# Retimed prefetches in the branch and output phases: residual tiles, third-branch gates and reloads of the mixed activations

A Trainium2 kernel in Tile, reviewed for correctness before it was run.

## The reference

~~~python
import jax, jax.numpy as jnp
from jax import lax
import numpy as np
D_MODEL = 2048
BATCH = 1
SEQ = 512
DEPTH = 1
HEAD_DIM = 64
A_Q_HEADS = 12
A_KV_HEADS = 4
A_GROUP = A_Q_HEADS // A_KV_HEADS
WINDOW = 128
BLOCK = 128
B_HEADS = 12
C_HEADS = 4
C_HEAD_DIM = 128
MEM_TOKENS = 256
N_BRANCHES = 3
A_WIDTH = A_Q_HEADS * HEAD_DIM
A_KV_WIDTH = A_KV_HEADS * HEAD_DIM
B_WIDTH = B_HEADS * HEAD_DIM
C_WIDTH = C_HEADS * C_HEAD_DIM
EPS = 1e-6
NEG = -1e30
IN_SIZES = (A_WIDTH, A_KV_WIDTH, A_KV_WIDTH, A_WIDTH,
            B_WIDTH, B_WIDTH, B_WIDTH, B_WIDTH, B_HEADS,
            C_WIDTH, C_WIDTH,
            N_BRANCHES * D_MODEL)
IN_WIDTH = sum(IN_SIZES)
IN_OFFSETS = tuple(int(o) for o in np.cumsum(IN_SIZES)[:-1])
kernel_name = "hybrid_swa_fox_memory_gated_block"
def rms_norm(x, gain):
    x32 = x.astype(jnp.float32)
    y = x32 * lax.rsqrt(jnp.mean(x32 * x32, axis=-1, keepdims=True) + EPS)
    return (y * gain.astype(jnp.float32)).astype(x.dtype)
def alibi_slopes(n_heads):
    h = jnp.arange(1, n_heads + 1, dtype=jnp.float32)
    return jnp.exp2(-8.0 * h / n_heads)
def sliding_window_attention(q, k, v, q_gain, k_gain, sinks):
    b, s, _, d = q.shape
    nb = s // BLOCK
    q = rms_norm(q, q_gain).astype(jnp.float32)
    k = rms_norm(k, k_gain).astype(jnp.float32)
    v = v.astype(jnp.float32)
    qb = q.reshape(b, nb, BLOCK, A_KV_HEADS, A_GROUP, d)
    pad = jnp.zeros((b, BLOCK, A_KV_HEADS, d), jnp.float32)
    kp = jnp.concatenate([pad, k], axis=1).reshape(b, nb + 1, BLOCK, A_KV_HEADS, d)
    vp = jnp.concatenate([pad, v], axis=1).reshape(b, nb + 1, BLOCK, A_KV_HEADS, d)
    kb = jnp.concatenate([kp[:, :-1], kp[:, 1:]], axis=2)
    vb = jnp.concatenate([vp[:, :-1], vp[:, 1:]], axis=2)
    scores = jnp.einsum('bnqkgd,bnskd->bnkgqs', qb, kb) * (d ** -0.5)
    qi = jnp.arange(BLOCK)[:, None]
    kj = jnp.arange(2 * BLOCK)[None, :]
    rel = qi + BLOCK - kj
    key_pos = jnp.arange(nb)[:, None, None] * BLOCK - BLOCK + kj[None]
    valid = (rel >= 0) & (rel < WINDOW) & (key_pos >= 0)
    slopes = alibi_slopes(A_Q_HEADS).reshape(A_KV_HEADS, A_GROUP)
    bias = -slopes[:, :, None, None] * rel.astype(jnp.float32)
    scores = jnp.where(valid[None, :, None, None], scores + bias[None, None], NEG)
    sink = sinks.astype(jnp.float32).reshape(A_KV_HEADS, A_GROUP)[None, None, :, :, None, None]
    m = jnp.maximum(jnp.max(scores, axis=-1, keepdims=True), sink)
    p = jnp.exp(scores - m)
    denom = jnp.sum(p, axis=-1, keepdims=True) + jnp.exp(sink - m)
    out = jnp.einsum('bnkgqs,bnskd->bnqkgd', p / denom, vb)
    return out.reshape(b, s, A_Q_HEADS * d)
def forgetting_attention(q, k, v, f_logit, q_gain, k_gain):
    b, s, h, d = q.shape
    nb = s // BLOCK
    q = rms_norm(q, q_gain).astype(jnp.float32)
    k = rms_norm(k, k_gain).astype(jnp.float32)
    v = v.astype(jnp.float32)
    log_f = jax.nn.log_sigmoid(f_logit.astype(jnp.float32))
    c = jnp.cumsum(log_f, axis=1).transpose(0, 2, 1)
    q_blocks = q.reshape(b, nb, BLOCK, h, d).transpose(1, 0, 2, 3, 4)
    cq_blocks = c.reshape(b, h, nb, BLOCK).transpose(2, 0, 1, 3)
    key_pos = jnp.arange(s)
    scale = d ** -0.5
    def block_fn(args):
        qb, cqb, n = args
        sc = jnp.einsum('bqhd,bshd->bhqs', qb, k) * scale + cqb[..., None] - c[:, :, None, :]
        qpos = n * BLOCK + jnp.arange(BLOCK)
        mask = key_pos[None, :] <= qpos[:, None]
        sc = jnp.where(mask[None, None], sc, NEG)
        p = jax.nn.softmax(sc, axis=-1)
        return jnp.einsum('bhqs,bshd->bqhd', p, v)
    out = lax.map(block_fn, (q_blocks, cq_blocks, jnp.arange(nb)))
    return out.transpose(1, 0, 2, 3, 4).reshape(b, s, h * d)
def memory_attention(q, mk, mv, q_gain, k_gain):
    b, s, h, d = q.shape
    q = rms_norm(q, q_gain).astype(jnp.float32)
    mk = rms_norm(mk, k_gain).astype(jnp.float32)
    sc = jnp.einsum('bthd,bmhd->bhtm', q, mk) * (d ** -0.5)
    p = jax.nn.softmax(sc, axis=-1)
    out = jnp.einsum('bhtm,bmhd->bthd', p, mv.astype(jnp.float32))
    return out.reshape(b, s, h * d)
def hybrid_layer(x, mem, norm_gain, mem_norm_gain, w_in, b_forget,
                 q_gain_a, k_gain_a, sinks_a, q_gain_b, k_gain_b, q_gain_c, k_gain_c,
                 w_mem_kv, w_branch_a, w_branch_b, w_branch_c, w_out):
    b, s, _ = x.shape
    hn = rms_norm(x, norm_gain)
    proj = hn @ w_in
    (qa, ka, va, za, qb, kb, vb, zb, fb, qc, zc, gate_logits) = jnp.split(proj, IN_OFFSETS, axis=-1)
    ya = sliding_window_attention(qa.reshape(b, s, A_Q_HEADS, HEAD_DIM),
                                  ka.reshape(b, s, A_KV_HEADS, HEAD_DIM),
                                  va.reshape(b, s, A_KV_HEADS, HEAD_DIM),
                                  q_gain_a, k_gain_a, sinks_a).astype(x.dtype)
    ua = (ya * jax.nn.silu(za)) @ w_branch_a
    yb = forgetting_attention(qb.reshape(b, s, B_HEADS, HEAD_DIM),
                              kb.reshape(b, s, B_HEADS, HEAD_DIM),
                              vb.reshape(b, s, B_HEADS, HEAD_DIM),
                              fb + b_forget, q_gain_b, k_gain_b).astype(x.dtype)
    ub = (yb * jax.nn.silu(zb)) @ w_branch_b
    mkv = rms_norm(mem, mem_norm_gain) @ w_mem_kv
    mk, mv = jnp.split(mkv, 2, axis=-1)
    mlen = mem.shape[1]
    yc = memory_attention(qc.reshape(b, s, C_HEADS, C_HEAD_DIM),
                          mk.reshape(b, mlen, C_HEADS, C_HEAD_DIM),
                          mv.reshape(b, mlen, C_HEADS, C_HEAD_DIM),
                          q_gain_c, k_gain_c).astype(x.dtype)
    uc = (yc * jax.nn.silu(zc)) @ w_branch_c
    g = jax.nn.sigmoid(gate_logits.reshape(b, s, N_BRANCHES, D_MODEL))
    y = g[:, :, 0] * ua + g[:, :, 1] * ub + g[:, :, 2] * uc
    return x + y @ w_out
def setup_inputs(seed: int = 0) -> dict:
    key = jax.random.key(seed)
    ks = jax.random.split(key, 20)
    f32 = jnp.float32
    nrm = lambda k, shape: jax.random.normal(k, shape, f32)
    return {
        "x": nrm(ks[0], (BATCH, SEQ, D_MODEL)),
        "mem": nrm(ks[1], (BATCH, MEM_TOKENS, D_MODEL)),
        "norm_gain": 1.0 + 0.02 * nrm(ks[2], (DEPTH, D_MODEL)),
        "mem_norm_gain": 1.0 + 0.02 * nrm(ks[3], (DEPTH, D_MODEL)),
        "w_in": nrm(ks[4], (DEPTH, D_MODEL, IN_WIDTH)) * D_MODEL ** -0.5,
        "b_forget": 3.0 + 0.5 * nrm(ks[5], (DEPTH, B_HEADS)),
        "q_gain_a": 1.0 + 0.02 * nrm(ks[6], (DEPTH, HEAD_DIM)),
        "k_gain_a": 1.0 + 0.02 * nrm(ks[7], (DEPTH, HEAD_DIM)),
        "sinks_a": 0.5 * nrm(ks[8], (DEPTH, A_Q_HEADS)),
        "q_gain_b": 1.0 + 0.02 * nrm(ks[9], (DEPTH, HEAD_DIM)),
        "k_gain_b": 1.0 + 0.02 * nrm(ks[10], (DEPTH, HEAD_DIM)),
        "q_gain_c": 1.0 + 0.02 * nrm(ks[11], (DEPTH, C_HEAD_DIM)),
        "k_gain_c": 1.0 + 0.02 * nrm(ks[12], (DEPTH, C_HEAD_DIM)),
        "w_mem_kv": nrm(ks[13], (DEPTH, D_MODEL, 2 * C_WIDTH)) * D_MODEL ** -0.5,
        "w_branch_a": nrm(ks[14], (DEPTH, A_WIDTH, D_MODEL)) * A_WIDTH ** -0.5,
        "w_branch_b": nrm(ks[15], (DEPTH, B_WIDTH, D_MODEL)) * B_WIDTH ** -0.5,
        "w_branch_c": nrm(ks[16], (DEPTH, C_WIDTH, D_MODEL)) * C_WIDTH ** -0.5,
        "w_out": nrm(ks[17], (DEPTH, D_MODEL, D_MODEL)) * D_MODEL ** -0.5,
    }
def reference(x, mem, norm_gain, mem_norm_gain, w_in, b_forget,
              q_gain_a, k_gain_a, sinks_a, q_gain_b, k_gain_b, q_gain_c, k_gain_c,
              w_mem_kv, w_branch_a, w_branch_b, w_branch_c, w_out):
    for layer in range(DEPTH):
        x = hybrid_layer(x, mem, norm_gain[layer], mem_norm_gain[layer], w_in[layer], b_forget[layer],
                         q_gain_a[layer], k_gain_a[layer], sinks_a[layer],
                         q_gain_b[layer], k_gain_b[layer], q_gain_c[layer], k_gain_c[layer],
                         w_mem_kv[layer], w_branch_a[layer], w_branch_b[layer], w_branch_c[layer],
                         w_out[layer])
    return x
_drawn_inputs = setup_inputs
def setup_inputs(seed=0):
    import zlib
    import numpy as np
    out = dict(_drawn_inputs(seed))
    spreads = {}
    factors = {'norm_gain': 8.0,
     'mem_norm_gain': 8.0,
     'b_forget': 2.972,
     'q_gain_a': 8.0,
     'k_gain_a': 8.0,
     'sinks_a': 200.0,
     'q_gain_b': 8.0,
     'k_gain_b': 8.0,
     'q_gain_c': 8.0,
     'k_gain_c': 8.0}
    for name, (base, spread) in spreads.items():
        noise = np.random.default_rng([zlib.crc32(name.encode()), seed]).standard_normal(out[name].shape)
        drawn = base * np.exp(spread * noise) if base else spread * noise
        out[name] = __import__('jax').numpy.asarray(drawn.astype(out[name].dtype))
    for name, factor in factors.items():
        out[name] = (out[name] * factor).astype(out[name].dtype)
    return out
~~~

## The kernel before

This version passed the check below.

Parts that the change does not touch are left out, as marked.

~~~python
import heapq
import itertools
from contextlib import ExitStack
import numpy as np
import concourse.bass as bass
import concourse.tile as tile
from concourse import mybir
from concourse._compat import with_exitstack
from concourse.masks import make_identity
F32 = mybir.dt.float32
F32R = mybir.dt.float32r
U16 = mybir.dt.uint16
AF = mybir.ActivationFunctionType
ALU = mybir.AluOpType
AX = mybir.AxisListType
PSUM = bass.MemoryType.PSUM
P = 128
D = 2048
S = 512
M = 256
KT = D // P
NT = S // P
EPS = 1e-6
NEG = -1e30
QA, KA, VA, ZA = 0, 768, 1024, 1280
QB, KB, VB, ZB, FB = 2048, 2816, 3584, 4352, 5120
QC, ZC, GATE = 5132, 5644, 6156
UK = 2
BOFF = (0, 512, 1024, 896)
BASES_B = ((15, 24, 35.5, 46, 54, 70.5), (15, 24, 34.5, 47, 58, 71.5))
BASES_A = (12, 19, 23.5, 37.5, 43, 48.5, 52, 69.5, 73.5, 78.5, 83, 89)
BASES_C = (11.5, 19, 26.5, 34)
STEPS_B = (-11, -8, -4, -2, 0, 1, 1.5, 2.5, 3, 5, 12, 12.5, 14, 15.5)
STEPS_A = (-6, -5, 0, -1.5, 6.5, 8, 11, -4)
STEPS_C = (-7, -5, 0.5, 1, 6.5, 8, 11)
@with_exitstack
def tile_hybrid_block(ctx, tc, xT, x, memT, mem, ng, mng, w_in, b_forget, gqa, gka, sinks, gqb, gkb, gqc, gkc,
# ... lines 38 to 40 left out
    cp = ctx.enter_context(tc.tile_pool(name="cp", bufs=1))
    yp = ctx.enter_context(tc.tile_pool(name="yp", bufs=1))
    wp = ctx.enter_context(tc.tile_pool(name="wp", bufs=2))
    ps = ctx.enter_context(tc.tile_pool(name="ps", bufs=2, space=PSUM))
    TAGS = ("b0", "b1", "b2", "b3")
    def f32(ap):
        return ap.bitcast(F32)
    cp.tile([P, 96], F32, name="lead")
    ident = cp.tile([P, P], F32, name="ident")
    make_identity(nc, ident)
    ah = [cp.tile([P, UK, S], F32R, name=f"ah{i}", tag=f"ah{i}") for i in range(KT // UK)]
    al = [cp.tile([P, UK, S], F32R, name=f"al{i}", tag=f"al{i}") for i in range(KT // UK)]
    def place(n, name, dtype=F32):
        return yp.tile([P, 2, S], dtype, tag=f"ys{n}", name=name)
# ... lines 55 to 59 left out
    rstdb = cp.tile([P, S], F32, name="rstdb")
    relt = cp.tile([P, 256], F32, name="relt")
    ngt = cp.tile([P, KT], F32, name="ngt")
    mngt = cp.tile([P, KT], F32, name="mngt")
    ac.dma_start(out=ngt, in_=ng)
    gains = {}
    mhalf = cp.tile([P, 8], F32, name="mhalf")
    po.memset(mhalf, -0.5)
    ac.activation(relt[:, :8], mhalf, AF.Exp)
    def late_constants():
        def gain(name, g, d):
            t = cp.tile([P, 1], F32, name=f"g_{name}")
            for o in range(0, P, d):
                sy.dma_start(out=t[o:o + d, :], in_=g)
            if name[0] == "q":
                t2 = cp.tile([P, 1], F32, name=f"gs_{name}")
# ... lines 76 to 86 left out
    nsink = cp.tile([P, 12], F32, name="nsink")
    bfor = cp.tile([P, 12], F32, name="bfor")
    rstds = cp.tile([P, 16], F32, name="rstds")
    rstd, rstd2, mrstd = rstds[:, 0:NT], rstds[:, NT:2 * NT], rstds[:, 2 * NT:2 * NT + 2]
    cq = cp.tile([P, NT, 12], F32, name="cq")
    cdram = nc.dram_tensor("c_rows", (12, S), F32, kind="Internal").ap()
    ysd = {n: nc.dram_tensor(f"ys_{n}", (k * P, S), F32, kind="Internal").ap() for n, k in (("A", 6), ("B", 6), ("C", 4))}
    gdr = [nc.dram_tensor(f"gates_{i}", (S, D), F32, kind="Internal").ap() for i in range(3)]
    yad = nc.dram_tensor("y_alpha", (D // 2, 1024), F32, kind="Internal").ap()
    xad = nc.dram_tensor("x_alpha", (D // 2, 1024), F32, kind="Internal").ap()
    xbd = nc.dram_tensor("x_beta", (D // 2, 768), F32, kind="Internal").ap()
# ... lines 98 to 137 left out
    def w_tile(which, dtype=F32R):
        return wp.tile([P, 2, 512], dtype, tag=f"w{which}", name=f"w{which}{cnt[0]}")
# ... lines 140 to 165 left out
    def bank(i, name):
        return ps.tile([P, 512], F32, tag=TAGS[i], name=name)
    class Stream:
# ... lines 169 to 178 left out
        def fetch(self, i):
            while self.fetched <= min(i, len(self.units) - 1):
                name, segs, kind, act, evac, pre, u, nu, banks = self.units[self.fetched]
                self.raw[self.fetched] = weights(u * P if kind == "mem" else u * UK * P, segs, kind != "mem")
                self.fetched += 1
        def load(self, i):
            while self.next_load <= min(i, len(self.units) - 1):
                j = self.next_load
                name, segs, kind, act, evac, pre, u, nu, banks = self.units[j]
                if pre is not None and kind != "mem":
                    pre(u)
                if j == 0:
# ... lines 191 to 198 left out
        def run(self, i):
            self.load(i + 1)
            if i >= 8:
                self.fetch(i + 2)
            name, segs, kind, act, evac, pre, u, nu, banks = self.units[i]
            ws = self.loaded.pop(i)
            xh, xl = act(u)
            last = u == nu - 1
            if kind == "mem":
                work = [(2 * c + t, c, 0, t) for c in range(2) for t in range(2)]
            elif last:
                work = [(b, k, k, b) for b in range(4) for k in range(UK)]
            else:
                work = [(b, k, k, b) for k in range(UK) for b in range(4)]
            todo = {}
            for b, w, k, t in work:
                todo[b] = todo.get(b, 0) + 3
                if u == 0 and b not in banks:
                    banks[b] = bank(2 + b // 2, f"{name}_{b}")
            fresh = set(banks) if u == 0 else set()
# ... lines 219 to 232 left out
            for ops in seqs:
                for b, pb, a, m in ops:
                    todo[b] -= 1
                    pe.matmul(pb, a, m, start=b in fresh, stop=last and not todo[b])
                    fresh.discard(b)
                    done += 1
                    if last and not todo[b]:
                        evac(b, banks[b])
                    if done % 3 == 0:
# ... lines 242 to 245 left out
    tok = tc.tile_pool(name="tok", bufs=1)
    tokp = tok.__enter__()
    early = tc.tile_pool(name="early", bufs=1)
# ... lines 249 to 254 left out
    def first_unit(segs):
        (w, c0, n), = segs
        raw, h, l = w_tile("a", F32), w_tile("b"), w_tile("c")
        t = earlyp.tile([P, UK, S], F32, tag="xraw", bufs=3, name="xraw0")
        res = []
        for k in range(UK):
            sy.dma_start(out=t[:, k, :], in_=xT[k * P:(k + 1) * P, :])
            sy.dma_start(out=raw[:, k, :n], in_=w[k * P:(k + 1) * P, c0:c0 + n])
        for k in range(UK):
# ... lines 264 to 267 left out
            low()
            res.append((hi, lo, n))
        return res
    def load_x(u):
        if u == 0:
            return
        t = earlyp.tile([P, UK, S], F32, tag="xraw", bufs=3, name=f"xraw{u}")
# ... lines 275 to 277 left out
    def square_sums(src, t, c, ss):
        r = earlyp.tile([P, 1024], F32, tag="xtok", bufs=4, name=f"xt{t}{c}")
        sy.dma_start(out=r, in_=src[t * P:(t + 1) * P, c * 1024:(c + 1) * 1024])
        later(6, lambda: ac.activation(r, r, AF.Square, accum_out=ss[:, t, c:c + 1]))
    def root(ss, out_ap, n):
        v = earlyp.tile([P, n], F32, name=f"v_{n}")
# ... lines 284 to 286 left out
    def x_norm(t0):
        ss = earlyp.tile([P, NT, 2], F32, name="ss_x")
# ... lines 289 to 293 left out
    def x_rows():
        bb = earlyp.tile([P, NT, P], F32, name="rstd_cols")
# ... lines 296 to 302 left out
    def mem_norm(t0):
        ss = earlyp.tile([P, 2, 2], F32, name="ss_m")
# ... lines 305 to 307 left out
    def qk_tile(name, tag, n, bufs):
        return tokp.tile([P, NT, n], F32, tag=tag, bufs=bufs, name=name)
    def normalise(t, nh, hd, name, wait, bare=None):
        n = nh * hd
        r = cp.tile([P, 3, 8], F32, tag="nr", bufs=4, name=f"nr_{name}")
        ss, v, rs = (r[:, i, :nh] for i in range(3))
        tv = t.rearrange("p (h d) -> p h d", d=hd)
        def square():
            j = tokp.tile([P, 512], F32, tag="sc", bufs=2, name=f"sq_{name}")
# ... lines 317 to 330 left out
    def evac_qk(key, tag, n, hd, bufs, scale=rstd, nt=NT, after=None, wait=0.5):
        nh = n // hd
        state = {}
        def f(b, pb, c0=0):
            if after is not None:
                after(b, pb)
            if b == 0:
                state["t"] = tokp.tile([P, nt, n], F32, tag=tag, bufs=bufs, name=f"t_{key}")
# ... lines 339 to 347 left out
    def evac_v(key, nh):
        state = {}
        def f(b, pb, c0=0):
            if b == 0:
                state["v"] = tokp.tile([P, NT, nh, P], F32R, tag="V", bufs=1, name=f"V_{key}")
# ... lines 353 to 361 left out
    fl = cp.tile([P, NT, 12], F32, name="fl")
# ... lines 363 to 367 left out
    def forget():
        def T(n):
            return earlyp.tile([P, NT * 12], F32, name=f"f_{n}")
# ... lines 371 to 389 left out
    def forget_rows(lfv):
# ... lines 391 to 395 left out
        rows = earlyp.tile([12, S], F32, name="f_rows")
        ve.tensor_copy(rows, tp[:12, :])
        zero = earlyp.tile([12, S], F32, name="f_zero")
        po.memset(zero, 0.0)
        cr = earlyp.tile([12, S], F32, name="f_cum")
# ... lines 401 to 424 left out
    def q_stack(tb, half, g, name, n=S):
        q = at.p.tile([P, S], F32R, tag="Q", bufs=3, name=name)
# ... lines 427 to 431 left out
    def k_stack(tb, half, g, name):
        kh = at.p.tile([P, S], F32R, tag="KH", bufs=3, name=name)
# ... lines 434 to 447 left out
    def pv_out(av, dst, half, name):
        def copy():
            tmp = tokp.tile([P, 512], F32, tag="sc", bufs=2, name=name)
# ... lines 451 to 463 left out
    def head_B(h, kv):
        s = {}
        def s1(i):
            q, kh, kl, v, hv, cb = kv()
            if i == 0:
                s["p"] = at.p.tile([P, 1280], F32, tag="P", bufs=2, name=f"pB{h}")
                s["den"] = cp.tile([P, 16], F32, tag="den", bufs=2, name=f"denB{h}")
            p, den = s["p"], s["den"]
            o = (0, 128, 384, 768)[i]
            n = (i + 1) * P
            bi = s["b", i]
            sb = sbank(f"sB{h}_{i}")
            scores(sb[:, :n], q, kh, kl, i, slice(0, n))
            pi = p[:, o:o + n]
            nm = den[:, 8 + i:9 + i]
            ve.tensor_tensor_reduce(out=pi, in0=sb[:, :n], in1=bi[:, :n], scale=-1.0, scalar=3.0e38,
                                    op0=ALU.add, op1=ALU.min, accum_out=nm)
            release("bias")
            later(0.5, lambda: ac.activation(pi, pi, AF.Exp, bias=nm, scale=-1.0, accum_out=den[:, i:i + 1]))
            later(2, lambda: scaled(pi, den, i, ve))
        def sb(i):
            n = (i + 1) * P
            bi = at.p.tile([P, S], F32, tag="bias", bufs=2, name=f"biB{h}_{i}")
            po.tensor_scalar(bi[:, :n], kv()[5][:, :n], -1.0, cq[:, i, h:h + 1], op0=ALU.mult, op1=ALU.add)
            po.affine_select(out=bi[:, i * P:n], in_=bi[:, i * P:n], pattern=[[-1, P]], compare_op=ALU.is_ge,
                             fill=NEG, base=0, channel_multiplier=1)
            s["b", i] = bi
        def s2(g):
            p = s["p"]
            if g == 0:
                s["hi"] = at.p.tile([P, 1280], F32R, tag="PH", bufs=1, name=f"phB{h}")
                s["lo"] = at.p.tile([P, 1280], F32R, tag="PL", bufs=1, name=f"plB{h}")
# ... lines 496 to 504 left out
        def s3():
            q, kh, kl, v, hv, cb = kv()
            av = avbank(f"avB{h}")
            for j in range(NT):
                n = S - j * P
                for w, t in enumerate((s["hi"], s["lo"])):
                    pe.matmul(av[:, j * P:], v[:, j, hv, :], t[:, BOFF[j]:BOFF[j] + n],
                              start=(j == 0 and w == 0), stop=(j == NT - 1 and w == 1))
            pv_out(av, ysv("B", h // 2)[(h % 2) * 64:(h % 2) * 64 + 64, :], h % 2, f"avsB{h}")
        def done():
# ... lines 515 to 523 left out
    def head_A(h, kv):
        s = {}
        def sb():
            bi = s["bi"] = at.p.tile([P, S], F32, tag="bias", bufs=2, name=f"biA{h}")
            po.tensor_scalar(bi[:, :256], relt, -float(slopes[h]), None, op0=ALU.mult)
        def s1(pr):
            q, kh, kl, v, hv = kv()
            if pr == 0:
                p = at.p.tile([P, 1280], F32, tag="P", bufs=2, name=f"pA{h}")
                s["den"] = cp.tile([P, 16], F32, tag="den", bufs=2, name=f"denA{h}")
                s["p"] = p[:, :1028].rearrange("p (i k) -> p i k", k=257)
                ve.tensor_copy(s["p"][:, :, 256:257], nsink[:, h:h + 1].unsqueeze(1).to_broadcast([P, NT, 1]))
            bi, den, pv = s["bi"], s["den"], s["p"]
            sb = sbank(f"sA{h}_{pr}").rearrange("p (i k) -> p i k", k=256)
            for i in (2 * pr, 2 * pr + 1):
                c = P if i == 0 else 0
                scores(sb[:, i % 2, c:], q, kh, kl, i, slice(i * P - P + c, i * P + P))
            for i in (2 * pr, 2 * pr + 1):
                c = P if i == 0 else 0
                nm = den[:, 8 + i:9 + i]
                ve.tensor_tensor_reduce(out=pv[:, i, c:256], in0=sb[:, i % 2, c:], in1=bi[:, c:256], scale=-1.0,
                                        scalar=nsink[:, h:h + 1], op0=ALU.add, op1=ALU.min, accum_out=nm)
                later(0.5, lambda i=i, c=c, nm=nm: ac.activation(
                    pv[:, i, c:257], pv[:, i, c:257], AF.Exp, bias=nm, scale=-1.0, accum_out=den[:, i:i + 1]))
                later(2, lambda i=i, c=c: scaled(pv[:, i, c:256], den, i))
        def s2(g):
            pv = s["p"]
            if g == 0:
                s["hi"] = at.p.tile([P, 1280], F32R, tag="PH", bufs=1, name=f"phA{h}")
                s["lo"] = at.p.tile([P, 1280], F32R, tag="PL", bufs=1, name=f"plA{h}")
# ... lines 554 to 563 left out
        def s3():
            q, kh, kl, v, hv = kv()
            av = avbank(f"avA{h}")
            for j in (0, 2, 1, 3):
                n = 256 if j < 3 else 128
                for w, t in enumerate((s["hi"], s["lo"])):
                    pe.matmul(av[:, j * P:j * P + n], v[:, j, hv, :], t[:, j * 256:j * 256 + n],
                              start=(j == 0 and w == 0), stop=(j == 3 and w == 1))
            pv_out(av, ysv("A", h // 2)[(h % 2) * 64:(h % 2) * 64 + 64, :], h % 2, f"avsA{h}")
        def done():
# ... lines 574 to 578 left out
    def head_C(h, kv):
        s = {}
        def s1(pr):
            qh, ql, kh, kl, vh, vl = kv()
            if pr == 0:
                p = at.p.tile([P, 1280], F32, tag="P", bufs=2, name=f"pC{h}")
                s["den"] = cp.tile([P, 16], F32, tag="den", bufs=2, name=f"denC{h}")
# ... lines 586 to 600 left out
        def s2(j):
            pv = s["p"]
            if j == 0:
                s["hi"] = at.p.tile([P, 1280], F32R, tag="PH", bufs=1, name=f"phC{h}")
                s["lo"] = at.p.tile([P, 1280], F32R, tag="PL", bufs=1, name=f"plC{h}")
# ... lines 606 to 625 left out
        return [(o[2], ["P"], lambda: s1(0)), (o[3], [], lambda: (s1(1), done())), (o[4], ["T", "PT"], lambda: s2(0)),
                (o[5], ["T"], lambda: (s2(1), release("P"))), (o[6], ["T"], lambda: (s3(), release("PT")))]
    def plan(bases, heads):
        t0 = clock[0]
        for base, steps in zip(bases, heads, strict=True):
            Chain(t0 + base, steps)
    def heads_B(part):
        cache = {}
        def prep(pr, which):
            if which == "q":
                cb = at.p.tile([P, 2, S], F32, tag="cb", bufs=2, name=f"cb{part}{pr}")
# ... lines 637 to 672 left out
    def heads_C():
        cache = {}
        def prep_q(h):
            tq = heads_T(toks[f"qC{h // 2}"], (h % 2) * P, NT, f"tqC{h}")
            qh = at.p.tile([P, S], F32R, tag="Q", bufs=3, name=f"qhC{h}")
            ql = at.p.tile([P, S], F32R, tag="Q", bufs=3, name=f"qlC{h}")
# ... lines 679 to 683 left out
        def prep_k(h):
            tk = heads_T(toks["mk"], h * P, 2, f"tkC{h}")
            kh = at.p.tile([P, S], F32R, tag="KH", bufs=3, name=f"khC{h}")
            kl = at.p.tile([P, S], F32R, tag="KH", bufs=3, name=f"klC{h}")
# ... lines 688 to 710 left out
    b_chunks(0)
    n_p1 = len(st.units)
    b_chunks(1)
    n_p2 = len(st.units)
    for part in range(2):
        st.add(f"qA{part}", [(w_in, QA + part * 384, 384)], "tok", act_x, KT, evac_qk(f"qA{part}", "tq", 384, 64, 2, wait=4))
    st.add("kvA", [(w_in, KA, 512)], "tok", act_x, KT, two(evac_qk("kA", "tk", 256, 64, 1), evac_v("vA", 4), 256))
    n_p3 = len(st.units)
    mact = {}
    def load_m(k0):
        if k0 == 0:
            mem_acts(0)
        if k0 % 2 == 1 and k0 + 1 < KT:
            mem_acts((k0 + 1) // 2)
    def mem_acts(u):
        t = tokp.tile([P, 512], F32, tag="sc", bufs=2, name=f"mraw{u}")
        tv = t.rearrange("p (k n) -> p k n", k=UK)
        sy.dma_start(out=tv, in_=memT[u * UK * P:(u + 1) * UK * P, :].rearrange("(k p) n -> p k n", p=P))
        hl = place(6 + u % 2, f"mhl{u}", F32R)
        h, l = (hl[:, i, :].rearrange("p (k n) -> p k n", k=UK) for i in range(2))
        mact[u] = (h, l)
# ... lines 732 to 743 left out
    def evac_m(b, pb):
# ... lines 745 to 748 left out
        if t == 0:
            mvs["v"] = tokp.tile([P, 2, 2, 512], F32R, tag="VC", bufs=1, name="V_C")
# ... lines 751 to 759 left out
    def evac_z(c):
        state, mul = {}, []
        def f(b, pb):
# ... lines 763 to 766 left out
            if e == 0:
                state[b] = (at.p.tile([P, 2, S], F32, tag="cb", bufs=2, name=f"z{br}{i}") if c < 2
                            else place(b // 2, f"z{br}{i}"))
            z = state[b - e]
            ve.tensor_tensor(z[:, e, :], pb, rstdb, op=ALU.mult)
            if e == 0:
                return
            later(1.5 + 1.5 * b if c == 3 else 0.5, lambda: ve.tensor_tensor(y, y, z, op=ALU.mult))
            def last():
                ve.tensor_tensor(y, y, z, op=ALU.mult)
                sy.dma_start(out=ysd[br][i * P:(i + 2) * P, :].rearrange("(k p) n -> p k n", p=P), in_=y)
            mul.append((z, last))
            if b == 3:
                dt = (70, 73, 74) if c == 0 else (8, 13, 19) if c == 3 else (1, 4, 5)
# ... lines 781 to 790 left out
    st.add("qC", [(w_in, QC, 512)], "tok", act_x, KT, two(ev_c[0], ev_c[1], 256))
    n_p4 = len(st.units)
    for c in range(1, 4):
        add_z(c)
    n_p5 = len(st.units)
    gp = []
    NP = KT // 2
    ax, ay = {}, {}
    FIRST = (("P1", 0, 0), ("P5", 1, 1), ("P6", 2, 3), ("P4", 3, 2))
    SECOND = (("P2", 1, 0), ("P7", 0, 2), ("P3", 2, 1))
    def tiles_of(t):
        return slice(t * P, (t + 1) * P), slice(2 * P + t * P, 2 * P + (t + 1) * P)
    ring = {"R": 0}
    def r_tile(name):
        ring["R"] += 1
        return place((0, 1, 2, 6)[ring["R"] % 4], f"{name}_{ring['R']}")
    def fetch_x(xs, u, dram):
        sy.dma_start(out=xs, in_=dram[u * 2 * P:(u + 1) * 2 * P, :].rearrange("(k p) n -> p k n", p=P))
    def blocks(xs):
        return xs.rearrange("p k (t n) -> p (k t) n", t=2)
    def parts(hi, lo, src, dt=0.5):
        ac.copy(hi, src)
        later(dt, lambda: ve.tensor_tensor(lo, src, f32(hi), op=ALU.subtract))
    def x_tiles(u, name):
        ax[u] = tuple(cp.tile([P, 4, 256], F32R, tag=f"a{p}{u}", name=f"x{p}{name}{u}") for p in "hl")
        return ax[u]
    def y_tiles(u, name):
        ay[u] = tuple(gp[0].tile([P, 3, 256], F32R, tag=f"b{p}{u}", name=f"y{p}{name}{u}") for p in "hl")
# ... lines 819 to 823 left out
    def plan_sums(t0):
        def one(u, n):
            xa, xb = (place(i, f"x{i}s{u}").rearrange("p k (t n) -> p (k t) n", t=2) for i in (n, n + 1))
            a, s1, s2, d = (xa[:, i, :] for i in range(4))
            s3, c, s4, b = (xb[:, i, :] for i in range(4))
# ... lines 829 to 843 left out
        for u in range(NP):
            at_slot(t0 + (0, 12, 24, 121, 129, 213, 220, 227)[u], lambda u=u: one(u, 3 + 2 * (u % 2)))
    class Late:
        def __init__(self):
            self.units = []
            self.done = {"load": 0, "sums": 0, "early": 0, "split": 0}
        def step(self, what, i, *args):
            while self.done[what] <= min(i, len(self.units) - 1):
                getattr(self.units[self.done[what]], what)(*args)
                self.done[what] += 1
        def run(self, lo, hi):
            for i in range(lo, hi):
                self.step("load", i + 4)
                early, split, sums, low = getattr(self.units[i], "when", None) or (0.5, 1, 3.5, 1)
                later(early, lambda i=i: self.step("early", i + 2))
                later(split, lambda i=i: self.step("split", i + 2, low))
                later(sums, lambda i=i: self.step("sums", i + 3))
                self.units[i].run()
    late = Late()
    wcnt = [0]
    def raw_tile():
        wcnt[0] += 1
        return gp[0].tile([P, 4, 512], F32, tag="raw", bufs=3, name=f"rawl{wcnt[0]}")
    hcnt = [0, 0]
    def half_tiles(n):
        hcnt[n] += 1
        if n == 1:
            return tuple(gp[0].tile([P, 2, 512], F32R, tag=f"w{i}", bufs=3, name=f"w{i}{hcnt[1]}") for i in "de")
# ... lines 872 to 877 left out
    class Product:
# ... lines 879 to 917 left out
        def run(self):
# ... lines 919 to 922 left out
            count = [0]
            units = sorted((self, other), key=lambda p: p.u)
            for n in (1, 0, 2):
                for p in units:
                    p.products(count, (t,), (n,))
        def products(self, count, ts, order=(0, 1, 2, 3)):
# ... lines 929 to 931 left out
            for n in order[:len(group)]:
                m, xa, wa = group[n]
                hi, lo = self.w[wa]
                for t in ts:
# ... lines 936 to 939 left out
                    for i, (x, w) in enumerate(((xh, hi), (xl, hi), (xh, lo))):
                        mm(count, o, x[:, xa, c], w, start=(u == 0 and i == 0), stop=(u == NP - 1 and i == 2))
                    if u == NP - 1:
                        self.done(m, t, o)
    class Blocks:
        def __init__(self, w, c, tags, finish, resid=None):
            self.w, self.c, self.tags, self.finish, self.resid = w, c, tags, finish, resid
            self.R, self.X, self.P5, self.banks = {}, {}, {}, {}
        def plan(self, g, done, pre=None):
            for u in range(NP):
                late.units.append(Product(self.w, self.c, u, g, self.tags[g], self.banks, done, pre))
        def quarters(self, t):
            return tuple(self.R[h, t][:, i, :] for h in range(2) for i in range(2))
        def tiles(self, t):
            for h in range(2):
                self.R[h, t] = r_tile("R")
        def load_resid(self):
            for n in range(4):
                h, t = n % 2, n // 2
                self.X[h, t] = place((5, 7, 3, 4)[n], f"res{self.c}_{n}")
                sy.dma_start(out=self.X[h, t], in_=self.resid[tiles_of(t)[h], self.c:self.c + 1024]
                             .rearrange("p (a n) -> p a n", a=2))
        def first_1(self, m, t, o):
            if m == "P1":
                self.tiles(t)
                ac.copy(self.R[0, t][:, 0, :], o)
                return
            c11, c12, c21, c22 = self.quarters(t)
            if m == "P5":
                self.P5[t] = o
            elif m == "P6":
                add(c21, o, c11)
                add(c12, self.P5[t], c21)
            elif m == "P4":
                sub(c21, c21, o)
                if self.resid is not None:
                    R, X = self.R, self.X
                    later(4 + 3 * t, lambda: add(c22, c12, X[1, t][:, 1, :]))
                    later(5 + 3 * t, lambda: (add(R[0, t], R[0, t], X[0, t]), add(c21, c21, X[1, t][:, 0, :])))
        def second_2(self, m, t, o):
# ... lines 980 to 982 left out
            elif m == "P7":
                add(c22, o, c12 if self.resid is None else c22)
                add(c21, o, c21)
                self.finish(1, t, self.R[1, t])
            else:
                add(c12, o, c12)
                self.finish(0, t, self.R[0, t])
        def last(self, m, t, o):
            c11, c12, c21, c22 = self.quarters(t)
            if m == "P7":
# ... lines 993 to 1011 left out
        def first_2(self, m, t, o):
# ... lines 1013 to 1023 left out
            else:
# ... lines 1025 to 1028 left out
                for i, f in enumerate(steps):
                    later((2.5, 4.5, 6.5, 8.5, 10, 11.5, 13, 14.5)[4 * t + i], f)
    def plan_x(left):
        def alpha(u):
            xs = place(2 + u % 2, f"xa{u}").rearrange("p k (t n) -> p (k t) n", t=2)
            sy.dma_start(out=xs, in_=xad[u * P:(u + 1) * P, :].rearrange("p (k n) -> p k n", n=256))
            later(5, lambda: parts(*x_tiles(u, "x"), xs, 1))
        def beta(u):
            if u % 2 == 0:
                beta.t = raw_tile()
            xs = beta.t[:, 2 * (u % 2):2 * (u % 2) + 2, :].rearrange("p k (t n) -> p (k t) n", t=2)[:, 0:3, :]
            sy.dma_start(out=xs, in_=xbd[u * P:(u + 1) * P, :].rearrange("p (k n) -> p k n", n=256))
            later(5, lambda: parts(*y_tiles(u, "x"), xs, 1))
        t0 = left - 32
        for u in range(NP):
            later(max(0, t0 - 16 + 2.5 * u), lambda u=u: beta(u))
            later(t0 - 0.5 + 4 * u, lambda u=u: alpha(u))
        for dt, what, i in ((11, "load", 0), (15, "load", 1), (19, "load", 2), (21, "sums", 0), (23, "sums", 1), (25, "sums", 2),
                            (27.5, "early", 0), (28.5, "split", 0), (30, "early", 1), (31.5, "load", 3), (32.5, "split", 1)):
            later(t0 + dt, lambda what=what, i=i: late.step(what, i))
    def gates(gi, cpair):
        c = cpair * 1024
        def finish(h, t, r):
            def fin():
                ac.activation(r, r, AF.Sigmoid)
                ac.dma_start(out=gdr[gi][tiles_of(t)[h], c:c + 1024].rearrange("p (a n) -> p a n", a=2), in_=r)
            later(3, fin)
        turn = 3 * (len(late.units) // (2 * NP))
        tags = [(turn + n) % 4 for n in range(4)]
        b = Blocks(w_in, GATE + gi * D + c, (tags, tags), finish)
        b.plan(0, b.first_1)
        b.plan(1, b.second_2)
    for gi in (1, 0, 2):
        for cpair in range(2):
            gates(gi, cpair)
    n_gates = len(late.units)
    BR = (("B", w_b, 3, 1, 0), ("A", w_a, 3, 0, 3), ("C", w_c, 2, 2, 6))
    y_split = {}
    y_acc = {}
    def plan_ys():
        def one(br, p, q):
            xs = place(3 + q % 2, f"y{br}{p}")
            fetch_x(xs, p, ysd[br])
            def two():
                h = cp.tile([P, UK, S], F32R, tag=f"ah{q}", name=f"ysh{q}")
                l = cp.tile([P, UK, S], F32R, tag=f"al{q}", name=f"ysl{q}")
                parts(h, l, xs, 1)
                y_split[q] = (h, l)
            later(6, two)
        for br, w, npair, gi, base in BR:
            for p in range(npair):
                later(5 * (base + p), lambda br=br, p=p, q=base + p: one(br, p, q))
    ucnt = [0]
    class Branch:
        def __init__(self, cg, bi, p, banks, g):
            self.cg, self.bi, self.p, self.banks, self.g = cg, bi, p, banks, g
        def load(self):
            br, w, npair, gi, base = BR[self.bi]
            self.raw = raw_tile()
            sy.dma_start(out=self.raw[:, 0:2, :],
# ... lines 1089 to 1094 left out
        def split(self, dt=1):
            br, w, npair, gi, base = BR[self.bi]
            self.hi, self.lo = half_tiles((self.cg * 8 + base + self.p) % 2)
            parts(self.hi, self.lo, self.raw[:, 0:2, :], 1)
        def fetch_g(self):
            br, w, npair, gi, base = BR[self.bi]
            for i in range(2):
                t = r_tile(f"g{br}")
                sy.dma_start(out=t, in_=gdr[gi][i * 2 * P:(i + 1) * 2 * P, self.cg * 512:(self.cg + 1) * 512]
                             .rearrange("(b p) n -> p b n", p=P))
                self.g["t", i] = t
                self.g[2 * i], self.g[2 * i + 1] = t[:, 0, :], t[:, 1, :]
        def run(self):
            br, w, npair, gi, base = BR[self.bi]
            xh, xl = y_split[base + self.p]
            first, last = self.p == 0, self.p == npair - 1
            if first:
                self.banks["tags"] = tags = ((2, 3), (0, 1))[ucnt[0] % 2]
                for b in range(4):
                    self.banks[b] = bank(tags[b // 2], f"u{br}{self.cg}_{b}")
                ucnt[0] += 1
            if self.bi < 2 and self.p == npair - 2:
                later(1, self.fetch_g)
            if self.bi == 1 and last:
                later(1, self.follower.fetch_g)
            count = [0]
            for b in range(4):
                c = slice(b * P, (b + 1) * P)
                for k in range(2):
                    for i, (x, wt) in enumerate(((xh, self.hi), (xl, self.hi), (xh, self.lo))):
                        mm(count, self.banks[b], x[:, k, c], wt[:, k, :], start=(first and k == 0 and i == 0),
                           stop=(last and k == 1 and i == 2))
                if last:
                    self.evac(b)
            if self.cg == 3 and last and self.bi == 0:
                plan_y()
        def evac(self, b):
            o, g = self.banks[b], self.g[b]
            if self.bi == 0:
                if b % 2 == 0:
                    y_acc["t"] = place(5 + b, f"y{self.cg}{b}")
                y_acc[b] = y_acc["t"][:, b % 2, :]
                ve.tensor_tensor(y_acc[b], o, g, op=ALU.mult)
                return
            y = y_acc[b]
            ve.tensor_tensor(g, o, g, op=ALU.mult)
            if self.bi == 1:
                po.tensor_tensor(y, y, g, op=ALU.add)
                return
            later(1, lambda: add(y, y, g))
            if b == 3:
                if self.cg < 3:
                    flip_dma(self.cg, dict(y_acc), dict(self.g))
                else:
                    flip(self.cg, dict(y_acc), self.banks["tags"])
    def plan_y():
        def one(u):
            xs = blocks(place(3 + u % 2, f"ya{u}"))
            sy.dma_start(out=xs, in_=yad[u * P:(u + 1) * P, :].rearrange("p (k n) -> p k n", n=256))
            later(5, lambda: parts(*x_tiles(u, "y"), xs, 1))
        for u in range(6):
            later((1, 3, 8, 10, 15, 17)[u], lambda u=u: one(u))
    def combine(u, copy):
        cg = u // 2
        xa, xb = (blocks(place(i, f"y{i}s{u}")) for i in (3, 4))
        a, s1, s2, d = (xa[:, i, :] for i in range(4))
        s3, c, s4, b = (xb[:, i, :] for i in range(4))
        for dst, j, h in ((b, 0, 1), (d, 1, 1), (a, 0, 0), (c, 1, 0)):
            copy(dst, j, h)
        def sums():
            add(s1, b, d)
            sub(s2, s1, a)
            sub(s3, a, b)
            sub(s4, c, s2)
            if cg < 3:
                sy.dma_start(out=yad[u * P:(u + 1) * P, :].rearrange("p (k n) -> p k n", n=256), in_=xa)
            parts(*y_tiles(u, "y"), xb[:, 0:3, :], 1)
            if cg == 3:
                later(2, lambda: parts(*x_tiles(u, "y"), xa, 1))
        later(1.5, sums)
    def flip(cg, y, tags):
# ... lines 1176 to 1196 left out
                                   in_=u16(g["t", h]).rearrange("p i n -> p (i n)"))
            back[h] = t.rearrange("p i (k n) -> p i k n", k=4)
        for h in range(2):
            for b in (2 * h, 2 * h + 1):
                later(0.5 + 0.5 * b, lambda b=b: halves(b))
            later(1.5 + h, lambda h=h: send(h))
        for q in range(2):
            later(6.5 + 4 * q, lambda q=q: combine(2 * cg + q, lambda dst, j, h: ac.copy(
                u16(dst).rearrange("p (n e) -> p e n", e=2), back[h][:, :, 2 * q + j, :])))
    for cg in range(4):
        for bi, (br, w, npair, gi, base) in enumerate(BR):
            banks, g = {}, {}
            for p in range(npair):
                late.units.append(Branch(cg, bi, p, banks, g))
            if bi == 2:
                late.units[-3].follower = late.units[-2]
    n_branch = len(late.units)
    def outputs(cpair, tags):
        c = cpair * 1024
        cols = slice(c, c + 1024)
        def finish(h, t, r, part=None, half=None):
            if part is None:
                (ac if h else sy).dma_start(out=out[tiles_of(t)[h], cols].rearrange("p (a n) -> p a n", a=2), in_=r)
            elif half is not None:
                c0 = c + part * 512 + half * 256
                (ac if half else sy).dma_start(out=out[tiles_of(t)[h], c0:c0 + 256], in_=r)
            else:
                (ac if part else sy).dma_start(out=out[tiles_of(t)[h], c + part * 512:c + (part + 1) * 512], in_=r)
        return Blocks(w_out, c, tags, finish, resid=x)
    left = outputs(0, ((1, 2, 3, 0), (2, 3, 0)))
    right = outputs(1, ((1, 3, 2, 0), (1, 3, 2)))
    def left_resid(u):
        if u == 6:
            left.load_resid()
            for t in range(2):
                later(7 + 2 * t, lambda t=t: left.add_resid(0, t))
    left.plan(1, left.second_1)
    left.plan(0, left.first_2, left_resid)
    right.plan(0, right.first_1)
    right.plan(1, right.last, lambda u: right.load_resid() if u == 0 else None)
    for g in (0, 3):
        for u in range(NP):
            late.units[g * NP + u - 4 * NP].when = (0.5, 1, 1.75, 1)
    for n, when in ((1, (2.25, 2.75, 1.75, 1)), (2, (1.25, 1.75, 4.5, 2)), (3, (1.25, 3.25, 1.75, 1))):
        late.units[n * NP - 1 - 4 * NP].when = when
    for t in range(2):
        late.units[-2 + t].partner = late.units[-1 - t], t
    def run(lo, hi):
        for k in range(lo, hi):
            st.run(k)
    manual = tc.manual_schedule(engines={mybir.EngineType.PE, mybir.EngineType.DVE, mybir.EngineType.Activation, mybir.EngineType.Pool})
    manual.__enter__()
    wz = earlyp.tile([P, S], F32R, name="wz")
    ve.memset(rstdb, 0.0)
    ve.tensor_copy(wz, rstdb)
# ... lines 1252 to 1262 left out
    atp = tc.tile_pool(name="at", bufs=1)
    at.p = atp.__enter__()
    for e in range(2):
        kt = at.p.tile([P, S], F32R, name=f"kl{e}", tag=f"kl{e}")
        po.memset(f32(kt[64:128, :]), 0.0)
        klt.append(kt)
    plan(BASES_B[0], heads_B(0))
    run(n_p1, n_p2)
    plan(BASES_B[1], heads_B(1))
    run(n_p2, n_p3)
    plan(BASES_A, heads_A())
    run(n_p3, n_p4)
    plan(BASES_C, heads_C())
    k = n_p4
    while k < n_p5 - 8 and (chains or k < n_p4 + 10 or clock[0] < chain_end[0] + 1.5):
        run(k, k + 1)
        k += 1
# ... lines 1280 to 1282 left out
    with tc.tile_pool(name="gp", bufs=1) as pool:
        gp.append(pool)
        plan_x(4 * (n_p5 - k))
        run(k, n_p5)
        late.run(0, n_gates - 8)
        plan_ys()
        late.run(n_gates - 8, len(late.units))
        flush()
        manual.__exit__(None, None, None)
_NAMES = ["xT", "x", "memT", "mem", "ng", "mng", "w_in", "b_forget", "gqa", "gka", "sinks", "gqb", "gkb", "gqc", "gkc",
          "w_mem", "w_a", "w_b", "w_c", "w_out", "relm"]
def kernel(**inputs):
# ... lines 1295 to 1313 left out
    for n in _NAMES:
        a = np.ascontiguousarray(vals[n])
        arrays[f"in_{n}_dram"] = a
        args[n] = nc.dram_tensor(f"in_{n}_dram", a.shape, mybir.dt.from_np(a.dtype), kind="ExternalInput").ap()
    out = nc.dram_tensor("out_0_dram", (S, D), F32, kind="ExternalOutput").ap()
# ... lines 1319 to 1323 left out
~~~

## The change

The change spreads DMA traffic around the end of the branch phase and the first output half. The third branch's gates are fetched one unit earlier. The `y_alpha` reloads move later, with more time between load and split. The left output's residual tiles are loaded one per unit on the ACT queue instead of four at once, while the right output keeps its loads together on the SP queue.

~~~diff
--- before.py
+++ after.py
@@ -952,14 +952,13 @@
             return tuple(self.R[h, t][:, i, :] for h in range(2) for i in range(2))
         def tiles(self, t):
             for h in range(2):
                 self.R[h, t] = r_tile("R")
-        def load_resid(self):
-            for n in range(4):
-                h, t = n % 2, n // 2
-                self.X[h, t] = place((5, 7, 3, 4)[n], f"res{self.c}_{n}")
-                sy.dma_start(out=self.X[h, t], in_=self.resid[tiles_of(t)[h], self.c:self.c + 1024]
-                             .rearrange("p (a n) -> p a n", a=2))
+        def load_resid(self, n, queue):
+            h, t = ((0, 0), (0, 1), (1, 0), (1, 1))[n]
+            self.X[h, t] = place((5, 7, 3, 4)[n], f"res{self.c}_{n}")
+            queue.dma_start(out=self.X[h, t], in_=self.resid[tiles_of(t)[h], self.c:self.c + 1024]
+                            .rearrange("p (a n) -> p a n", a=2))
         def first_1(self, m, t, o):
             if m == "P1":
                 self.tiles(t)
                 ac.copy(self.R[0, t][:, 0, :], o)
@@ -1114,10 +1113,10 @@
                     self.banks[b] = bank(tags[b // 2], f"u{br}{self.cg}_{b}")
                 ucnt[0] += 1
             if self.bi < 2 and self.p == npair - 2:
                 later(1, self.fetch_g)
-            if self.bi == 1 and last:
-                later(1, self.follower.fetch_g)
+                if self.bi == 1:
+                    later(2, self.follower.fetch_g)
             count = [0]
             for b in range(4):
                 c = slice(b * P, (b + 1) * P)
                 for k in range(2):
@@ -1150,11 +1149,11 @@
     def plan_y():
         def one(u):
             xs = blocks(place(3 + u % 2, f"ya{u}"))
             sy.dma_start(out=xs, in_=yad[u * P:(u + 1) * P, :].rearrange("p (k n) -> p k n", n=256))
-            later(5, lambda: parts(*x_tiles(u, "y"), xs, 1))
+            later(7, lambda: parts(*x_tiles(u, "y"), xs, 1))
         for u in range(6):
-            later((1, 3, 8, 10, 15, 17)[u], lambda u=u: one(u))
+            later((3, 5, 19, 21, 25, 27)[u], lambda u=u: one(u))
     def combine(u, copy):
         cg = u // 2
         xa, xb = (blocks(place(i, f"y{i}s{u}")) for i in (3, 4))
         a, s1, s2, d = (xa[:, i, :] for i in range(4))
@@ -1208,9 +1207,9 @@
             banks, g = {}, {}
             for p in range(npair):
                 late.units.append(Branch(cg, bi, p, banks, g))
             if bi == 2:
-                late.units[-3].follower = late.units[-2]
+                late.units[-4].follower = late.units[-2]
     n_branch = len(late.units)
     def outputs(cpair, tags):
         c = cpair * 1024
         cols = slice(c, c + 1024)
@@ -1225,16 +1224,17 @@
         return Blocks(w_out, c, tags, finish, resid=x)
     left = outputs(0, ((1, 2, 3, 0), (2, 3, 0)))
     right = outputs(1, ((1, 3, 2, 0), (1, 3, 2)))
     def left_resid(u):
+        if 3 <= u < 7:
+            later(5, lambda: left.load_resid(u - 3, ac))
         if u == 6:
-            left.load_resid()
             for t in range(2):
                 later(7 + 2 * t, lambda t=t: left.add_resid(0, t))
     left.plan(1, left.second_1)
     left.plan(0, left.first_2, left_resid)
     right.plan(0, right.first_1)
-    right.plan(1, right.last, lambda u: right.load_resid() if u == 0 else None)
+    right.plan(1, right.last, lambda u: [right.load_resid(n, sy) for n in range(4)] if u == 0 else None)
     for g in (0, 3):
         for u in range(NP):
             late.units[g * NP + u - 4 * NP].when = (0.5, 1, 1.75, 1)
     for n, when in ((1, (2.25, 2.75, 1.75, 1)), (2, (1.25, 1.75, 4.5, 2)), (3, (1.25, 3.25, 1.75, 1))):
~~~

## The check

The check is the build for the chip, then a run in the instruction-level simulator with its race detector on. The run must end, and the outputs must be finite and agree with the reference within bounds. The ways it can end:

A. it passes
B. a data race: two accesses to the same memory (SBUF, PSUM or DRAM) that nothing orders, a PSUM bank conflict among them
C. a semaphore race: a wait that different increments can meet, or an increment or clear that is not ordered with a wait and can change what the wait sees
D. deadlock or hang: instructions wait on each other for ever, whether the build finds the cycle, the simulator stops, or the run times out
E. NaN or inf turns up in an output or on the way
F. wrong values: finite, but they differ from the reference by more than the check allows
G. a read of memory that was never written or still holds another tile's data, or an access out of bounds
H. the build refuses the kernel: no space, an operand or instruction that the hardware rules do not allow, or a check of the builder such as low-precision accumulation
I. the chip stops the program with an error

## The review, before the run

Clock used: three matmuls advance half a slot. A branch unit (24 matmuls) is therefore 4 slots, a FIRST unit 4 and a SECOND unit 3. PE, DVE, ACT and Pool are under `manual_schedule`, so each executes in code order. SP is not in that list, so its DMAs may wait for a slot while others pass.

**Gate fetch: safe.** At `bi == 2` the last five units are A0, A1, A2, C0, C1, so `late.units[-4]` is A1, the unit with `p == npair - 2`. Its `follower` is C0, which shares `g` with C1. The `r_tile` call order stays B, A, C (delays 1 and 2). C's two tiles take the tags of B's gates, which DVE last reads in B2, before A1 starts.

**Residual loads: safe as far as shown.** `u` is a parameter of `left_resid`, so each lambda keeps its own value. Assuming `pre` is called in `run`, the loads fall at slots 17, 21, 25 and 29 of left FIRST. `add_resid(0, t)` follows at 31 and 33, after `X[0, 0]` and `X[0, 1]`. The new `(h, t)` order changes which `ys` tag holds which tile and the order of the loads, and readers go through `X[h, t]`. The earlier tenants of `ys5`, `ys7`, `ys3` and `ys4` are finished by then, so the ACT-issued DMAs have nothing later on ACT to wait for. The hidden part of `first_2` would have to read `X[1, 1]` before slot 29 to break this. The right output still loads at SECOND `u == 0`, before the `later(4 + 3 * t, ...)` adds.

**`plan_y`: least trust.** Take slot 0 at the end of B2 of `cg == 3`. A runs to 12 and C to 20. Left SECOND runs 20 to 44, and left FIRST starts at 44. Reload `u` writes `place(3 + u % 2)`, one buffer per tag. `parts` reads it on ACT after the delay and on DVE one slot later.

- Before: loads at 1, 3, 8, 10, 15, 17; ACT reads at 6, 8, 13, 15, 20, 22. Both tags are free by 23.
- After: loads at 3, 5, 19, 21, 25, 27; ACT reads at 10, 12, 26, 28, 32, 34. The last DVE read is at 35.

The load at 25 is coded before the read at 26 of the same tag. That alone is harmless, because an SP DMA can wait for the slot.

The other user of these tags is `combine`, through `place(i, f"y{i}s{u}")` for `i in (3, 4)`. `flip(3)` is called when C ends, at slot 20, and leads to `combine(6)` and `combine(7)`. Their copies run on an ordered engine; Pool cannot read PSUM if the source is a PE transpose.

The final `later(1, lambda: add(y, y, g))` lands at 21, so `combine(6)` can follow from about 22. It must also come by about 36, because left SECOND needs `ay[6]` at 38.

If it falls between 22 and 34, its copy claims `ys3` or `ys4` behind a reload whose own ACT and DVE reads come later on the same engines. For example, a copy at 24 waits for the release of `ya2`. That release needs the ACT copy at 26, which stands behind the waiting copy. No reordering is allowed, so this is a cycle over slots that the build would find.

It is free of a cycle only if `combine(6)` comes at 34 or later. The delay inside `flip` is not visible. The old timing was packed as tightly as the tags allowed and ended at 23, which suggests `combine(6)` follows soon after.

**Other checks.** `yad` rows 0 to 5 are written by about slot 0, before the first reload at 3. Tags `ah`/`al` 0 to 5 are free of branch operands by slot 12; the new writes to 2 to 5 start at 26. `ax[u]` is set by 34, before FIRST at 44. PSUM use and arithmetic are unchanged, so wrong values, NaN and races are unlikely.

Chances: A 0.27, B 0.02, C 0.01, D 0.60, E 0.01, F 0.03, G 0.02, H 0.04, I 0.00.

Forecast: D

## The result

The version deadlocked.

~~~text
DeadlockException: Deadlock detected!
Tile ya4_12168 (needed by I-12169, InstDMACopy from kernel.py::1152) is waiting for a slot of tag 'ys3' of pool 'yp' (bufs=1); all of that tag's slots are held by ya2_12093.
Tile y4s6_12185 (needed by I-12186, InstTensorCopy from kernel.py::1183) is waiting for a slot of tag 'ys4' of pool 'yp' (bufs=1); all of that tag's slots are held by ya3_12120.
Tile rawl140_12244 (needed by I-12245, InstDMACopy from kernel.py::890) is waiting for a slot of tag 'raw' of pool 'gp' (bufs=3); all of that tag's slots are held by rawl137_12106, rawl138_12145, rawl139_12196.
Tile yt7_0_12264 (needed by I-12265, InstMatmult from kernel.py::1181) is waiting for a slot of tag 'b1' of pool 'ps' (bufs=2); all of that tag's slots are held by yt6_0_12170, yt6_1_12175.
If the tiles on a line above must be live at the same time, raise bufs= for their tag or give some of them another tag.
  line 1319, in kernel: with tile.TileContext(nc) as tc:
~~~

## The repair

A later version passed the same check. Against the failing version:

~~~diff
--- before.py
+++ after.py
@@ -1141,24 +1141,24 @@
                 po.tensor_tensor(y, y, g, op=ALU.add)
                 return
             later(1, lambda: add(y, y, g))
             if b == 3:
                 if self.cg < 3:
                     flip_dma(self.cg, dict(y_acc), dict(self.g))
                 else:
                     flip(self.cg, dict(y_acc), self.banks["tags"])
     def plan_y():
-        def one(u):
-            xs = blocks(place(3 + u % 2, f"ya{u}"))
+        def one(u, dt):
+            xs = blocks(place(4 - u, f"ya{u}") if u < 2 else r_tile(f"ya{u}"))
             sy.dma_start(out=xs, in_=yad[u * P:(u + 1) * P, :].rearrange("p (k n) -> p k n", n=256))
-            later(7, lambda: parts(*x_tiles(u, "y"), xs, 1))
+            later(dt, lambda: parts(*x_tiles(u, "y"), xs, 1))
         for u in range(6):
-            later((3, 5, 19, 21, 25, 27)[u], lambda u=u: one(u))
+            later((1, 3, 13, 15, 29, 31)[u], lambda u=u: one(u, (6, 6, 6, 6, 7, 7)[u]))
     def combine(u, copy):
         cg = u // 2
         xa, xb = (blocks(place(i, f"y{i}s{u}")) for i in (3, 4))
         a, s1, s2, d = (xa[:, i, :] for i in range(4))
         s3, c, s4, b = (xb[:, i, :] for i in range(4))
         for dst, j, h in ((b, 0, 1), (d, 1, 1), (a, 0, 0), (c, 1, 0)):
             copy(dst, j, h)
         def sums():
             add(s1, b, d)
~~~

## Why

The fault is in `plan_y`. The new load times `(3, 5, 19, 21, 25, 27)[u]` and the delay `later(7, ...)` keep `ys3` and `ys4` occupied when `combine(6)` needs both. Each tag has one buffer: the message says `bufs=1`.

The slots below are those of the review, where slot 0 is the end of B2 of `cg == 3`. They rest on three matmuls per half slot, which `plan_x(4 * (n_p5 - k))` supports for a unit of 24 matmuls. The tile numbers in the message rise in the same order as the timetable and are read as code order.

- `ya2` takes `ys3` at slot 19. Its split is coded at 26 on ACT and at 27 on DVE.
- `ya3` takes `ys4` at slot 21. Its split is coded at 28 and 29.
- The DMA of `ya4` for `ys3` is coded at slot 25.
- Then comes the TensorCopy that first writes `y4s6`. The name is `place(4, ...)` in `combine(6)`. The first destination there is `b = xb[:, 3, :]`, which lies in `ys4`.
- `ya5`, the next reload of `ys4`, is coded at slot 27. The message names `y4s6`, not `ya5`, as the waiter for `ys4`. So the copy very probably comes before slot 27.

The holder's load thus comes first, the waiting copy second, and the holder's readers third. The copy waits for `ya3` to be released. That needs `ac.copy(hi, src)` and the DVE subtract of `parts`, at 28 and 29, behind the copy. ACT and DVE are both under `manual_schedule` and keep code order. Pool cannot read PSUM, so if the copy's source is the PSUM tile `yt6`, it runs on ACT or DVE. Either way one reader of `ya3` stands behind it, and the cycle closes.

The other lines of the message read as consequences. `ya4` waits for `ya2`, whose split has not finished. `yt7_0` waits for `b1`, held by `yt6_0` and `yt6_1`, whose copies out are blocked. `rawl140` waits for raw tiles that the late units must still split.

The old times did not meet this. Their splits ended at 22 on ACT and 23 on DVE, before a copy at 25 to 27.

The repair leaves only `ya0` and `ya1` on combine's tags, by `place(4 - u, f"ya{u}") if u < 2`. They load at 1 and 3, and their last reads are at 8 and 10. `ya2` to `ya5` go to `r_tile`, whose tags are 0, 1, 2 and 6, so `combine` no longer waits for them. This removes the cycle and does not merely silence the check.

The new times fit the ring. In the printed code for this column group it serves two tiles each for B, A and C, so `ya2` and `ya3` at 13 and 15 take the tags of A's gates. Pool last reads those at about slot 12. `ya4` and `ya5` at 29 and 31 take the tags of C's gates, used until at least 21. Four extra calls bring the ring of four back to its position.

The swap to `4 - u` and the 6 or 7 slot delays do not look needed against this cycle. The residual loads and the earlier gate fetch stay in the passing version, so they are not enough to cause the failure.

The evidence does not settle which engine runs the copy or the exact delay inside `flip`. Nor does it settle whether the tag change alone, or the new times on the old tags, would pass; neither was run.

## On a chip

The builder raised the exception at `with tile.TileContext(nc) as tc:`, so this version never reached a chip. The same engine order turned into semaphore waits should hang one, since the Trainium skill, "Debugging Trainium Hangs", lists an unsatisfiable set of dependencies or waits as a cause of hangs; this was not run.

## The review in hindsight

The review named the place, the mechanism and the letter. The deciding step was to look for another user of `ys3` and `ys4` in those slots, find `combine` through `place(i, f"y{i}s{u}")`, and compare its window with the new read times. Since the delay inside `flip` is hidden, it bounded the slot of `combine(6)` between about 22 and about 36, the upper end from `ay[6]`, and concluded that a copy before the last split would stand ahead of that split on an ordered engine.

One detail was off and one was loose.

- "a copy at 24 waits for the release of `ya2`" names the wrong holder for the first copy that waits. The first destination in `combine` is `b`, which lies in `xb`, hence in `ys4`, and at slot 24 `ya3` holds that tag. The message shows exactly this pair.
- "free of a cycle only if `combine(6)` comes at 34 or later" holds as a lower bound but is loose for DVE: by the review's own line "The last DVE read is at 35", a copy on DVE would have to come after that read.

Neither changes the forecast. It rightly cleared the residual loads and the gate fetch, which the passing version keeps.

## What to carry to other kernels

When a prefetch is moved later or its delay is lengthened, list every tile that shares its tag and compare each tile's first write with the last read of the tile before it. With one buffer and engines held to code order, a first write coded before the previous tile's reader on the same engine is a deadlock. A DMA on a freely ordered queue can wait for a slot without itself holding up the readers that free it, while an ordered engine that waits blocks every reader coded behind it on that engine, including one that would free the slot.
